# A change to a kernel

A Trainium2 kernel in Tile. Each change is traced through the code before it is run; then its result is given, and at the end why.

## The inputs

From the reference program:

~~~python
D_MODEL = 1024
BATCH = 1
SEQ = 512
DEPTH = 1
SSD_EXPAND = 2
D_INNER = SSD_EXPAND * D_MODEL
SSD_HEAD_DIM = 64
SSD_HEADS = D_INNER // SSD_HEAD_DIM
SSD_GROUPS = 8
D_STATE = 128
SSD_CONV = 4
SSD_CHUNK = 128
SSD_CONV_DIM = D_INNER + 2 * SSD_GROUPS * D_STATE
SSD_NORM_GROUP = D_INNER // SSD_GROUPS
ATTN_WINDOWS = (128, 512, 2048)
ATTN_DILATIONS = (1, 4, 16)
ATTN_N_GROUPS = 3
ATTN_HEADS_PER_GROUP = 8
ATTN_HEAD_DIM = 64
ATTN_BLOCK = 128
ATTN_WIDTH = ATTN_N_GROUPS * ATTN_HEADS_PER_GROUP * ATTN_HEAD_DIM
ATTN_OUT = ATTN_HEADS_PER_GROUP * ATTN_HEAD_DIM
D_FF = 2816
FFN_CONV = 3
EPS = 1e-6
IN_WIDTHS = (D_INNER, SSD_CONV_DIM, SSD_HEADS, ATTN_WIDTH, ATTN_WIDTH, ATTN_WIDTH, D_MODEL, D_MODEL)
IN_SPLITS = tuple(sum(IN_WIDTHS[:i + 1]) for i in range(len(IN_WIDTHS) - 1))
D_IN_PROJ = sum(IN_WIDTHS)
kernel_name = 'hybrid_ssd_dilated_attn_block'
_drawn_inputs = setup_inputs
def setup_inputs(seed: int = 0) -> dict:
    key = jax.random.key(seed)
    ks = jax.random.split(key, 20)
    f32 = jnp.float32
    def dense(k, shape, fan_in):
        return jax.random.normal(k, shape, f32) * fan_in ** -0.5
    def gain(k, shape):
        return 1.0 + 0.05 * jax.random.normal(k, shape, f32)
    x = jax.random.normal(ks[0], (BATCH, SEQ, D_MODEL), f32)
    norm1_g = gain(ks[1], (DEPTH, D_MODEL))
    w_in = dense(ks[2], (DEPTH, D_MODEL, D_IN_PROJ), D_MODEL)
    ssd_conv_w = dense(ks[3], (DEPTH, SSD_CONV, SSD_CONV_DIM), SSD_CONV)
    ssd_conv_b = 0.02 * jax.random.normal(ks[4], (DEPTH, SSD_CONV_DIM), f32)
    dt0 = jnp.exp(jax.random.uniform(ks[5], (DEPTH, SSD_HEADS), f32, math.log(1e-3), math.log(1e-1)))
    dt_bias = dt0 + jnp.log(-jnp.expm1(-dt0))
    a_log = jnp.log(jax.random.uniform(ks[6], (DEPTH, SSD_HEADS), f32, 1.0, 16.0))
    d_skip = 1.0 + 0.1 * jax.random.normal(ks[7], (DEPTH, SSD_HEADS), f32)
    ssd_norm_g = gain(ks[8], (DEPTH, D_INNER))
    w_ssd_proj = dense(ks[9], (DEPTH, D_INNER, D_MODEL), D_INNER)
    q_norm_g = gain(ks[10], (DEPTH, ATTN_HEAD_DIM))
    k_norm_g = gain(ks[11], (DEPTH, ATTN_HEAD_DIM))
    w_attn_proj = dense(ks[12], (DEPTH, ATTN_OUT, D_MODEL), ATTN_OUT)
    w_out = dense(ks[13], (DEPTH, D_MODEL, D_MODEL), D_MODEL)
    norm2_g = gain(ks[14], (DEPTH, D_MODEL))
    w_up = dense(ks[15], (DEPTH, D_MODEL, 2 * D_FF), D_MODEL)
    ffn_conv_w = dense(ks[16], (DEPTH, FFN_CONV, 2 * D_FF), FFN_CONV)
    ffn_conv_b = 0.02 * jax.random.normal(ks[17], (DEPTH, 2 * D_FF), f32)
    w_down = dense(ks[18], (DEPTH, D_FF, D_MODEL), D_FF)
    return {'x': x, 'norm1_g': norm1_g, 'w_in': w_in, 'ssd_conv_w': ssd_conv_w, 'ssd_conv_b': ssd_conv_b,
            'dt_bias': dt_bias, 'a_log': a_log, 'd_skip': d_skip, 'ssd_norm_g': ssd_norm_g,
            'w_ssd_proj': w_ssd_proj, 'q_norm_g': q_norm_g, 'k_norm_g': k_norm_g,
            'w_attn_proj': w_attn_proj, 'w_out': w_out, 'norm2_g': norm2_g, 'w_up': w_up,
            'ffn_conv_w': ffn_conv_w, 'ffn_conv_b': ffn_conv_b, 'w_down': w_down}
def setup_inputs(seed=0):
    import zlib
    import numpy as np
    out = dict(_drawn_inputs(seed))
    spreads = {}
    factors = {'ssd_conv_b': 3.782, 'q_norm_g': 8.0, 'k_norm_g': 8.0, 'ffn_conv_b': 4.343}
    for name, (base, spread) in spreads.items():
        noise = np.random.default_rng([zlib.crc32(name.encode()), seed]).standard_normal(out[name].shape)
        drawn = base * np.exp(spread * noise) if base else spread * noise
        out[name] = __import__('jax').numpy.asarray(drawn.astype(out[name].dtype))
    for name, factor in factors.items():
        out[name] = (out[name] * factor).astype(out[name].dtype)
    return out
~~~

## The kernel

This version passes the check below.

~~~python
from contextlib import ExitStack
import concourse.bass as bass
import concourse.tile as tile
from concourse import mybir
from concourse.masks import make_identity
from concourse._compat import with_exitstack
F32 = mybir.dt.float32
F32R = mybir.dt.float32r
AF = mybir.ActivationFunctionType
ALU = mybir.AluOpType
AX = mybir.AxisListType
PSUM = bass.MemoryType.PSUM
DRAM = bass.MemoryType.DRAM
P = 128
S = 512
NT = S // P
D = 1024
KD = D // P
EPS = 1e-6
NEG = -1.0e30
LAG, PVLAG, QLAG = 2, 2, 4
LW = (3, 0, 0)
COMB = 11
G0, G1, GN = (2, 1, 1, 1), (5, 2, 4, 2), (7, 2, 2)
G2W, YL = 4, 3
NL = (1, 3, 2, 1)
Z0, XS0, B0, C0, DT0 = 0, 2048, 4096, 5120, 6144
Q0, K0, V0, GS0, GA0 = 6176, 7712, 9248, 10784, 11808
DFF = 2816
NF = DFF // P
@with_exitstack
def kernel_body(
    ctx: ExitStack,
    tc: tile.TileContext,
    x, norm1_g, w_in, ssd_conv_w, ssd_conv_b, dt_bias, a_log, d_skip, ssd_norm_g,
    w_ssd_proj, q_norm_g, k_norm_g, w_attn_proj, w_out, norm2_g, w_up,
    ffn_conv_w, ffn_conv_b, w_down, out,
):
    nc = tc.nc
    x, out = x[0], out[0]
    w_in, w_ssd_proj, w_attn_proj, w_out, w_up, w_down = (
        w[0] for w in (w_in, w_ssd_proj, w_attn_proj, w_out, w_up, w_down))
    def stt(o, a, s, b, op0, op1):
        nc.vector.scalar_tensor_tensor(o, a, s, b, op0=op0, op1=op1)
    def pool(name, side="left", bufs=1):
        return tc.tile_pool(name=name, bufs=bufs, side=side, reuse_waits="tile")
    cp = ctx.enter_context(pool("const"))
    wp = ctx.enter_context(pool("weights"))
    pp = ctx.enter_context(tc.tile_pool(name="psum", bufs=1, space=PSUM))
    dp = ctx.enter_context(tc.tile_pool(name="dram", bufs=1, space=DRAM))
    def bank(tag, name):
        return pp.tile([P, 512], F32, tag=tag, name=name, bufs={"mm": 4, "tr": 2, "aux": 2}[tag])
    def chan_piece(w, c0, n, k0=0, nk=KD):
        return w[k0 * P:(k0 + nk) * P, c0:c0 + n].rearrange("(k p) c -> p k c", p=P)
    pieces = []
    for g in range(3):
        for c0 in ((V0, Q0, K0) if g < 2 else (Q0, K0, V0)):
            pieces += [chan_piece(w_in, c0 + g * 512, 512, k, 2) for k in range(0, KD, 2)]
    for g in range(8):
        pieces += [chan_piece(w_in, c, P) for c in (
            B0 + g * P, C0 + g * P, XS0 + g * 256, XS0 + g * 256 + P, Z0 + g * 256, Z0 + g * 256 + P)]
    pieces += [chan_piece(w_in, c0 + m * P, P) for c0 in (GS0, GA0) for m in range(KD)]
    pieces += [chan_piece(w_attn_proj, m * 256, 256, 0, 4) for m in range(4)]
    pieces += [chan_piece(w_ssd_proj, m * 512, 512, k, 2) for m in range(2) for k in range(0, 16, 2)]
    pieces += [chan_piece(w_out, n * 512, 512, k, 2) for n in range(2) for k in range(0, KD, 2)]
    pieces += [chan_piece(w_up, i * DFF + m * P, P) for m in range(NF) for i in range(2)]
    pieces += [chan_piece(w_down, n * 512, 512, k, 2) for n in range(2) for k in range(0, NF, 2)]
    raws, made = [], []
    used = [0]
    def load_piece():
        n = len(raws)
        raw = wp.tile([P, pieces[n].shape[1], pieces[n].shape[2]], F32, tag="raw", name=f"raw{n}", bufs=3)
        nc.sync.dma_start(raw, pieces[n])
        raws.append(raw)
    def make_piece():
        n = len(made)
        if n == len(pieces):
            return
        if n == len(raws):
            load_piece()
        raw, shape = raws[n], list(raws[n].shape)
        hi = wp.tile(shape, F32R, tag="whi", name=f"whi{n}", bufs=3)
        lo = wp.tile(shape, F32R, tag="wlo", name=f"wlo{n}", bufs=3)
        nc.scalar.copy(hi, raw)
        nc.vector.tensor_sub(lo, raw, hi.bitcast(F32))
        made.append((hi, lo))
    def prefetch(n=2):
        while len(made) < min(used[0] + n, len(pieces)):
            make_piece()
    def next_piece(ahead=1):
        i = used[0]
        used[0] += 1
        while len(made) < min(i + 1 + ahead, len(pieces)):
            make_piece()
        return made[i]
    sides = []
    def tick():
        for s in list(sides):
            if s[1] > 0:
                s[1] -= 1
                continue
            try:
                s[1] = (next(s[0]) or 1) - 1
            except StopIteration:
                sides.remove(s)
    def start(gen, wait=0):
        sides.append([gen, wait])
    def finish():
        while sides:
            tick()
    def mm_chan(ps, w, xh, xl, c=0, n=P, nk=KD, t0=0, nt=S, ticks=True, lo_first=False):
        hi, lo = w
        i, total = 0, 3 * nk
        for a, b in ((hi, xh), (lo, xh), (hi, xl)) if lo_first else ((hi, xh), (hi, xl), (lo, xh)):
            for k in range(nk):
                nc.tensor.matmul(ps[:, t0:t0 + nt], a[:, k, c:c + n], b[:, k, t0:t0 + nt],
                                 start=(i == 0), stop=(i == total - 1))
                i += 1
                if ticks and i == 12 and total > 12:
                    prefetch()
                    tick()
    ctx.enter_context(tc.manual_schedule(engines={mybir.EngineType.PE}))
    ident = cp.tile([P, P], F32, tag="ident", name="ident")
    make_identity(nc, ident)
    ones = cp.tile([P, P], F32, tag="ones", name="ones")
    nc.vector.memset(ones, 1.0)
    ones_r = cp.tile([P, 1], F32R, tag="ones_r", name="ones_r")
    nc.vector.tensor_copy(ones_r, ones[:, 0:1])
    nhalf = cp.tile([P, 1], F32, tag="nhalf", name="nhalf")
    nc.vector.memset(nhalf, -0.5)
    epsb = cp.tile([P, 1], F32, tag="epsb", name="epsb")
    nc.vector.memset(epsb, EPS)
    triu = cp.tile([P, P], F32, tag="triu", name="triu")
    nc.gpsimd.affine_select(out=triu, in_=ones, pattern=[[1, P]], compare_op=ALU.is_ge,
                            fill=0.0, base=0, channel_multiplier=-1)
    tril = cp.tile([P, P], F32, tag="tril", name="tril")
    nc.gpsimd.affine_select(out=tril, in_=ones, pattern=[[-1, P]], compare_op=ALU.is_ge,
                            fill=0.0, base=0, channel_multiplier=1)
    sc = cp.tile([P, 376], F32, tag="sc", name="sc")
    CW, CB, GS, FB, QG, DB, FW = 0, 128, 168, 192, 236, 238, 239
    qkg = sc[:, 372:374]
    dsk = cp.tile([P, 16], F32, tag="dsk", name="dsk")
    dtb = cp.tile([64, 1], F32, tag="dtb", name="dtb")
    nc.gpsimd.memset(dtb, 0.0)
    acs = cp.tile([P, NT, 32], F32, tag="acs", name="acs")
    dtt = cp.tile([P, NT, 32], F32, tag="dtt", name="dtt")
    dtd = cp.tile([P, NT, 32], F32, tag="dtd", name="dtd")
    cdec = cp.tile([P, NT, 32], F32, tag="cdec", name="cdec")
    wd2 = cp.tile([P, KD, 64], F32R, tag="wd2", name="wd2")
    scr_a = dp.tile([32, S], F32, tag="scr_a", name="scr_a")
    scr_e = dp.tile([32, S], F32, tag="scr_e", name="scr_e")
    stat = dp.tile([S, 3, 16], F32, tag="stat", name="stat")
    scr_v = dp.tile([8, S], F32, tag="scr_v", name="scr_v")
    scr_r = dp.tile([8, S], F32, tag="scr_r", name="scr_r")
    scr_f = dp.tile([24, S], F32, tag="scr_f", name="scr_f")
    comb_cm = pool("comb")
    comb = comb_cm.__enter__()
    hT_cm = pool("hT")
    hT = hT_cm.__enter__()
    hh = hT.tile([P, KD, S], F32R, tag="hh", name="hh")
    hl = hT.tile([P, KD, S], F32R, tag="hl", name="hl")
    ap_cm = pool("attn_out", side="right")
    ap = ap_cm.__enter__()
    ah = ap.tile([P, 4, S], F32R, tag="ah", name="ah")
    al = ap.tile([P, 4, S], F32R, tag="al", name="al")
    yp_cm = pool("ssd_y", side="right")
    yp = yp_cm.__enter__()
    ysb = yp.tile([P, 16, S], F32, tag="ysb", name="ysb")
    def wide(b):
        return ysb[:, b:b + 2, :].rearrange("p a b -> p (a b)")
    def rstd(ss, rs, n):
        nc.vector.tensor_scalar(ss, ss, 1.0 / n, EPS, op0=ALU.mult, op1=ALU.add)
        return nc.gpsimd.tensor_tensor(rs, ss, nhalf.broadcast_to(tuple(ss.shape)) if ss.shape[1] > 1 else nhalf, op=ALU.pow)
    def transpose_half(hn, t, half, name, oh, ol):
        ps = bank("tr", f"tr_{name}{t}_{half}")
        for k in range(4):
            kk = half * 4 + k
            nc.tensor.transpose(ps[:, k * P:(k + 1) * P], hn[:, kk * P:(kk + 1) * P], ident)
        p3 = ps.rearrange("p (k t) -> p k t", k=4)
        o = (slice(None), slice(half * 4, half * 4 + 4), slice(t * P, (t + 1) * P))
        nc.scalar.copy(oh[o], p3)
        return lambda: nc.vector.tensor_sub(ol[o], p3, oh[o].bitcast(F32))
    gbr = ysb[0:1, 14:16, :].rearrange("p a b -> p (a b)")
    nc.sync.dma_start(gbr, norm1_g)
    for t in range(NT):
        nc.sync.dma_start(wide(2 * t), x[t * P:(t + 1) * P, :])
        if t < 2:
            load_piece()
    def warm(n, name):
        ps = bank("tr", f"ps_warm{name}")
        for i in range(n):
            nc.tensor.matmul(ps[:, :P], ones, ones, start=True, stop=True)
    gb1 = []
    def gain(i):
        ps = bank("aux", f"ps_gb{i}")
        nc.tensor.matmul(ps, ones[0:1, :], gbr[:, i * 512:(i + 1) * 512], start=True, stop=True)
        gb1.append(ps)
    warm(4, "a")
    gain(0)
    gain(1)
    rs1, rest, marks = {}, {}, {}
    def first_norm(t):
        xt = wide(2 * t)
        ss = cp.tile([P, 1], F32, tag="ss", name=f"ss_{t}", bufs=4)
        rs1[t] = cp.tile([P, 1], F32, tag="rs", name=f"rs_{t}", bufs=4)
        nc.scalar.activation(wide(12), xt, AF.Square, accum_out=ss)
        marks["pow"] = rstd(ss, rs1[t], D)
    def first_scale(t, half):
        c = slice(half * 512, (half + 1) * 512)
        xt = wide(2 * t)[:, c]
        stt(xt, xt, rs1[t], gb1[half], ALU.mult, ALU.mult)
    def first_t(t, half):
        rest[t, half] = transpose_half(wide(2 * t), t, half, "x", hh, hl)
    def first_l(t, half):
        rest[t, half]()
    def params():
        r1, r2, r3, r4 = (ysb[:n, 12, i * P:(i + 1) * P] for i, n in enumerate((128, 111, 88, 44)))
        dskr = ysb[:, 13, 0:32]
        nc.sync.dma_start(r1, ssd_conv_w[0].rearrange("k (b p) -> (k b) p", p=P))
        o = 0
        for v, n in ((ssd_conv_b, 32), (norm1_g, 8), (ssd_norm_g, 16), (norm2_g, 8), (ffn_conv_b, 44)):
            nc.sync.dma_start(r2[o:o + n, :], v[0].rearrange("(b p) -> b p", p=P))
            o += n
        for j, v in enumerate((q_norm_g, k_norm_g)):
            for i in range(2):
                nc.sync.dma_start(r2[o + j:o + j + 1, i * 64:(i + 1) * 64], v)
        nc.sync.dma_start(r2[o + 2:o + 3, 0:32], dt_bias)
        nc.sync.dma_start(r3, ffn_conv_w[0, 0:2].rearrange("k (b p) -> (k b) p", p=P))
        nc.sync.dma_start(r4, ffn_conv_w[0, 2].rearrange("(b p) -> b p", p=P))
        nc.sync.dma_start(dskr, d_skip[0].partition_broadcast(P))
        yield 3
        ps = bank("tr", "ps_sc")
        o = 0
        for r, n in ((r1, 128), (r2, 111), (r3, 88), (r4, 44)):
            nc.tensor.transpose(ps[:, o:o + n], r, ident[:n, :n])
            o += n
        nc.vector.tensor_copy(sc[:, :371], ps[:, :371])
        with tc.issue_after(marks["pow"].ins):
            nc.gpsimd.tensor_scalar(qkg[:, 0:1], sc[:, QG:QG + 1], 0.125, None, op0=ALU.mult)
            nc.gpsimd.tensor_copy(qkg[:, 1:2], sc[:, QG + 1:QG + 2])
            nc.gpsimd.tensor_copy(dtb[0:32], sc[0:32, DB:DB + 1])
            for i in range(2):
                c = slice(i * 64, (i + 1) * 64)
                nc.gpsimd.tensor_copy(dsk[c, :], dskr[c].rearrange("p (b i) -> p i b", i=2)[:, i, :])
    def time_steps():
        def small(i):
            return ysb[:, 13, i * P:(i + 1) * P] if i < 4 else ysb[:, 15, (i - 4) * P:(i - 3) * P]
        wdt = ysb[:, 14, 0:256].rearrange("p (k c) -> p k c", k=KD)
        nc.sync.dma_start(wdt, chan_piece(w_in, DT0, 32))
        abc = cp.tile([P, 32], F32, tag="abc", name="abc")
        nc.sync.dma_start(abc, a_log[0].partition_broadcast(P))
        yield 8
        with tc.issue_after(marks["pow"].ins):
            nc.gpsimd.tensor_copy(wd2[:, :, 0:32], wdt)
            nc.gpsimd.tensor_sub(wd2[:, :, 32:64], wdt, wd2[:, :, 0:32].bitcast(F32))
        with tc.issue_after(marks["v"].ins):
            nc.scalar.activation(abc, abc, AF.Exp)
        yield 1
        ps = bank("aux", "ps_dt")
        for i, h in enumerate((hh, hl)):
            for k in range(KD):
                nc.tensor.matmul(ps[:64, :], wd2[:, k, :], h[:, k, :],
                                 start=(i == 0 and k == 0), stop=(i == 1 and k == KD - 1))
        dtr = ysb[0:64, 12, :]
        nc.scalar.activation(dtr, ps[:64, :], AF.Identity, bias=dtb, scale=1.0)
        yield 1
        ps = bank("aux", "ps_dtT")
        for c in range(NT):
            nc.tensor.transpose(ps[:, c * 64:(c + 1) * 64], dtr[:, c * P:(c + 1) * P], ident[:64, :64])
        v, e, r, s_, s2, h = (small(i) for i in range(6))
        dt4 = ps[:, :256].rearrange("p (c i h) -> p i c h", c=NT, i=2)
        v3 = v.rearrange("p (c h) -> p c h", c=NT)
        nc.vector.tensor_copy(v3, dt4[:, 1])
        nc.vector.tensor_add(v3, v3, dt4[:, 0])
        stt(e, v, -1.0, v, ALU.mult, ALU.max)
        nc.scalar.activation(e, e, AF.Exp, scale=-1.0)
        yield 1
        nc.vector.tensor_scalar(r, e, 2.0, None, op0=ALU.add)
        nc.vector.reciprocal(r, r)
        nc.vector.tensor_mul(s_, e, r)
        nc.vector.tensor_mul(s2, s_, s_)
        nc.vector.tensor_scalar(h, s2, 1.0 / 17, None, op0=ALU.mult)
        yield 1
        for d in (15, 13, 11, 9, 7, 5, 3):
            stt(h, h, 1.0 / d, s2, ALU.add, ALU.mult)
        stt(h, h, 1.0, s_, ALU.add, ALU.mult)
        yield 1
        nc.vector.tensor_scalar(v, v, 0.0, None, op0=ALU.max)
        dt2 = dtt.rearrange("p c h -> p (c h)")
        stt(dt2, h, 2.0, v, ALU.mult, ALU.add)
        av = small(6)
        stt(av.rearrange("p (c h) -> p c h", c=NT), dtt, -1.0, abc.unsqueeze(1).broadcast_to((P, NT, 32)),
            ALU.mult, ALU.mult)
        yield 1
        ps = bank("aux", "ps_acs")
        nc.tensor.matmul(ps[:, 0:P], triu, av, start=True, stop=True)
        nc.tensor.matmul(ps[:, P:2 * P], ones, av, start=True, stop=True)
        acs2 = acs.rearrange("p c h -> p (c h)")
        nc.vector.tensor_copy(acs2, ps[:, 0:P])
        nc.scalar.activation(cdec.rearrange("p c h -> p (c h)"), ps[:, P:2 * P], AF.Exp)
        dd, ea = small(1), small(2)
        nc.vector.tensor_sub(dd, ps[:, P:2 * P], acs2)
        nc.vector.tensor_scalar(dd, dd, 0.0, None, op0=ALU.min)
        nc.scalar.activation(dd, dd, AF.Exp)
        nc.vector.tensor_mul(dtd.rearrange("p c h -> p (c h)"), dt2, dd)
        nc.scalar.activation(ea, acs2, AF.Exp)
        yield 2
        ps = bank("aux", "ps_acsT")
        nc.tensor.transpose(ps[:, 0:P], acs2, ident)
        nc.tensor.transpose(ps[:, P:2 * P], ea, ident)
        at = ysb[:, 14, 256:512].rearrange("p (j l) -> p j l", j=2)
        nc.vector.tensor_copy(at, ps[:, :2 * P].rearrange("p (j l) -> p j l", j=2))
        for j, scr in enumerate((scr_a, scr_e)):
            for c in range(NT):
                nc.sync.dma_start(scr[:, c * P:(c + 1) * P], at[c * 32:(c + 1) * 32, j, :])
    start(params(), 1)
    start(time_steps(), 6)
    aa_cm = pool("attn_a", side="right")
    aa = aa_cm.__enter__()
    ab_cm = pool("attn_b", side="right")
    ab = ab_cm.__enter__()
    mneg = aa.tile([P, 3, P], F32, tag="mneg", name="mneg")
    def masks():
        for j, src in enumerate((triu, tril)):
            nc.vector.tensor_scalar(mneg[:, j, :], src, -NEG, NEG, op0=ALU.mult, op1=ALU.add)
        res4 = aa.tile([P, 4], F32, tag="res4", name="res4")
        nc.vector.reduce_sum(res4, ident.rearrange("p (a b) -> p b a", b=4), axis=AX.X)
        nc.vector.tensor_mul(mneg[:, 2, :].rearrange("p (a b) -> p a b", b=4),
                             tril.rearrange("p (a b) -> p a b", b=4),
                             res4.unsqueeze(1).broadcast_to((P, 32, 4)))
        nc.vector.tensor_scalar(mneg[:, 2, :], mneg[:, 2, :], -NEG, NEG, op0=ALU.mult, op1=ALU.add)
        yield 1
    start(masks(), 3)
    kz = aa.tile([P, 4, 2, S], F32, tag="kz", name="kz")
    nc.gpsimd.memset(kz[64:128, :, 0, :], 0.0)
    nc.gpsimd.memset(kz[0:64, :, 1, :], 0.0)
    vts = [(aa, ab)[i].tile([P, NT, 512], F32, tag=f"vt{i}", name=f"vt{i}") for i in range(2)]
    qts = [(aa, ab)[i].tile([P, 4, S], F32, tag=f"qt{i}", name=f"qt{i}") for i in range(2)]
    sts = [comb.tile([P, NT, 2, 8], F32, tag=f"st{g}", name=f"st{g}") for g in range(3)]
    def tok(g, k, b, h):
        if g == 0:
            return h[:, k, b * P:(b + 1) * P]
        return h[:, k, :].rearrange("p (i q) -> p q i", q=4)[:, b, :]
    def proj_tok(g, name, fin, first=False):
        pss = [bank("mm", f"ps_{name}{b}") for b in range(NT)]
        def part(b, kq, w):
            for j, (w, xx) in enumerate(((w[0], hh), (w[0], hl), (w[1], hh))):
                for k in range(2):
                    nc.tensor.matmul(pss[b], tok(g, kq * 2 + k, b, xx), w[:, k, :],
                                     start=(kq == 0 and j == 0 and k == 0),
                                     stop=(kq == 3 and j == 2 and k == 1))
        if first:
            used[0] = 2
            with tc.manual_schedule(engines={mybir.EngineType.DVE, mybir.EngineType.Activation}):
                first_norm(0)
                warm(3, "b")
                first_scale(0, 0)
                make_piece()
                first_norm(1)
                first_t(0, 0)
                warm(2, "c")
                first_scale(0, 1)
                first_l(0, 0)
                part(0, 0, made[0])
                first_scale(1, 0)
                make_piece()
                first_norm(2)
                first_t(1, 0)
                first_scale(2, 0)
                first_norm(3)
                part(0, 1, made[1])
                first_l(1, 0)
                first_t(2, 0)
                first_scale(3, 0)
                part(1, 0, made[0])
                part(1, 1, made[1])
                first_t(0, 1)
                first_l(2, 0)
                first_t(3, 0)
                first_scale(1, 1)
                part(2, 0, made[0])
                part(2, 1, made[1])
                first_l(3, 0)
                first_l(0, 1)
                first_t(1, 1)
                first_scale(2, 1)
                make_piece()
                part(3, 0, made[0])
                first_scale(3, 1)
                first_l(1, 1)
                part(3, 1, made[1])
                first_t(2, 1)
                part(0, 2, made[2])
                first_t(3, 1)
                first_l(2, 1)
                part(1, 2, made[2])
                first_l(3, 1)
                make_piece()
                part(2, 2, made[2])
                part(3, 2, made[2])
                used[0] = 3
        for kq in range(3 if first else 0, 4):
            w = next_piece()
            for b in range(NT):
                part(b, kq, w)
                if kq == 3:
                    fin(b, pss[b])
                if b == 1:
                    prefetch()
                if b % 2:
                    tick()
    def norm_heads(which, g, b, ps):
        nm = f"{which}_{g}_{b}"
        qr = ab.tile([P, 512], F32, tag="qr", name=f"qr{nm}", bufs=4)
        nc.scalar.copy(qr, ps)
        sq = ab.tile([P, 512], F32, tag="qsq", name=f"qsq{nm}", bufs=1)
        nc.scalar.activation(sq, qr, AF.Square)
        ss = ab.tile([P, 8], F32, tag="qss", name=f"qss{nm}", bufs=4)
        nc.vector.reduce_sum(ss, sq.rearrange("p (h d) -> p h d", h=8), axis=AX.X)
        rs = ab.tile([P, 8], F32, tag="qrs", name=f"qrs{nm}", bufs=4)
        rstd(ss, rs, 64)
        def later():
            q3 = qr.rearrange("p (h d) -> p h d", h=8)
            nc.vector.tensor_mul(q3, q3, rs.unsqueeze(2).broadcast_to((P, 8, 64)))
            yield 1
            ps = bank("tr", f"ps_tq{nm}")
            for j in range(4):
                nc.tensor.transpose(ps[:, j * P:(j + 1) * P], qr[:, j * P:(j + 1) * P], ident)
            p3 = ps.rearrange("p (j t) -> p j t", j=4)
            bs = slice(b * P, (b + 1) * P)
            if which == 0:
                nc.scalar.activation(qts[g % 2][:, :, bs], p3, AF.Copy, scale=qkg[:, 0:1])
            else:
                nc.scalar.activation(kz[0:64, :, 0, bs], p3[0:64], AF.Copy, scale=qkg[0:64, 1:2])
                nc.vector.tensor_scalar(kz[64:128, :, 1, bs], p3[64:128], qkg[64:128, 1:2], None, op0=ALU.mult)
        start(later(), QLAG)
    pv = {}
    def chain(g, j, b, nb):
        nm = f"{g}_{j}_{b}"
        qt, vt, st = qts[g % 2], vts[g % 2], sts[g]
        nk = 2 if (g == 0 and b > 0) else 1
        n = nk * P
        k0 = (b - nk + 1) * P
        w = nb * 2 * n
        ps = bank("aux", f"ps_s{nm}")
        for i in range(nb):
            nc.tensor.matmul(ps[:, i * 2 * n:(i + 1) * 2 * n], qt[:, j, (b + i) * P:(b + i + 1) * P],
                             kz[:, j, :, k0 + i * P:k0 + i * P + n], start=True, stop=True)
        s = aa.tile([P, 512], F32, tag="s", name=f"s{nm}", bufs=3)
        s3 = s[:, :w].rearrange("p (r k) -> p r k", k=n)
        mk = mneg[:, 2] if g == 2 else mneg[:, 2 - nk:2].rearrange("p a k -> p (a k)")
        nc.vector.tensor_add(s3, ps[:, :w].rearrange("p (r k) -> p r k", k=n),
                             mk.unsqueeze(1).broadcast_to((P, 2 * nb, n)))
        nc.vector.reduce_max(st[:, b:b + nb, 0, 2 * j:2 * j + 2], s3.rearrange("p (b h) k -> p b h k", h=2),
                             axis=AX.X, negate=True)
        for i in range(nb):
            for h in range(2):
                nc.scalar.activation(s3[:, 2 * i + h], s3[:, 2 * i + h], AF.Exp, bias=st[:, b + i, 0, 2 * j + h:2 * j + h + 1],
                                     accum_out=st[:, b + i, 1, 2 * j + h:2 * j + h + 1])
        yield LAG
        pst = bank("tr", f"ps_pt{nm}")
        for o in range(0, w, P):
            nc.tensor.transpose(pst[:, o:o + P], s[:, o:o + P], ident)
        pt = aa.tile([P, 512], F32, tag="pt", name=f"pt{nm}", bufs=3)
        nc.scalar.copy(pt[:, :w], pst[:, :w])
        yield PVLAG
        if b == 0:
            pv[g, j] = bank("aux", f"ps_pv{g}_{j}")
        pso = pv[g, j]
        for i in range(nb):
            for h in range(2):
                for kb in range(nk):
                    o = ((i * 2 + h) * nk + kb) * P
                    nc.tensor.matmul(pso[h * 64:(h + 1) * 64, (b + i) * P:(b + i + 1) * P],
                                     vt[:, b + i - nk + 1 + kb, (2 * j + h) * 64:(2 * j + h + 1) * 64],
                                     pt[:, o:o + P], start=(kb == 0), stop=(kb == nk - 1))
        if b + nb == NT:
            o = ysb[:, 4 + 4 * g + j, :]
            if g == 0:
                nc.vector.tensor_copy(o, pso)
            else:
                nc.vector.tensor_copy(o.rearrange("p (i q) -> p q i", q=4), pso.rearrange("p (q i) -> p q i", q=4))
            if j == 3:
                for c in range(NT):
                    dst = (stat[c * P:(c + 1) * P, g, :] if g == 0 else
                           stat.rearrange("(i q) g s -> q i g s", q=4)[c, :, g, :])
                    nc.sync.dma_start(dst, st[:, c].rearrange("p a h -> p (a h)"))
                if g == 2:
                    start(combine(), COMB)
    def launch(g):
        nb = 1 if g == 0 else 2
        for j in range(4):
            for b in range(0, NT, nb):
                start(chain(g, j, b, nb))
                yield 1
    def combine():
        st = comb.tile([P, NT, 3, 2, 8], F32, tag="cst", name="cst")
        nc.sync.dma_start(st, stat.rearrange("(t p) g (a h) -> p t g a h", p=P, a=2))
        yield 1
        mx = comb.tile([P, NT, 8], F32, tag="mx", name="mx")
        nc.vector.tensor_tensor(mx, st[:, :, 0, 0, :], st[:, :, 1, 0, :], op=ALU.min)
        nc.vector.tensor_tensor(mx, mx, st[:, :, 2, 0, :], op=ALU.min)
        f = comb.tile([P, NT, 3, 8], F32, tag="f", name="f")
        for g in range(3):
            nc.vector.tensor_sub(f[:, :, g, :], mx, st[:, :, g, 0, :])
        nc.scalar.activation(f, f, AF.Exp)
        den = comb.tile([P, NT, 8], F32, tag="den", name="den")
        tmp = comb.tile([P, NT, 3, 8], F32, tag="tmp", name="tmp")
        for g in range(3):
            nc.vector.tensor_mul(tmp[:, :, g, :], f[:, :, g, :], st[:, :, g, 1, :])
        nc.vector.tensor_add(den, tmp[:, :, 0, :], tmp[:, :, 1, :])
        nc.vector.tensor_add(den, den, tmp[:, :, 2, :])
        nc.vector.reciprocal(den, den)
        for g in range(3):
            nc.vector.tensor_mul(f[:, :, g, :], f[:, :, g, :], den)
        yield 2
        ps = bank("tr", "ps_fT")
        for t in range(NT):
            nc.tensor.transpose(ps[:24, t * P:(t + 1) * P], f[:, t].rearrange("p g h -> p (g h)"), ident)
        ft = comb.tile([24, S], F32, tag="ft", name="ft")
        nc.vector.tensor_copy(ft, ps[:24, :])
        nc.sync.dma_start(scr_f, ft)
        yield 2
        fbs = {}
        def load(j, g):
            fbs[j, g] = comb.tile([P, S], F32, tag="fb", name=f"fb{j}_{g}", bufs=3)
            for i in range(2):
                r = g * 8 + 2 * j + i
                nc.sync.dma_start(fbs[j, g][i * 64:(i + 1) * 64, :], scr_f[r, :].partition_broadcast(64))
        for g in range(3):
            load(0, g)
        yield 2
        for j in range(4):
            acc = ysb[:, 4 + j, :]
            for g in range(3):
                num = ysb[:, 4 + 4 * g + j, :]
                nc.vector.tensor_mul(num, num, fbs[j, g])
                if g > 0:
                    nc.vector.tensor_add(acc, acc, num)
                if j < 3:
                    load(j + 1, g)
            nc.scalar.copy(ah[:, j, :], acc)
            yield 1
            nc.vector.tensor_sub(al[:, j, :], acc, ah[:, j, :].bitcast(F32))
            yield 1
    for g in range(3):
        def keep_v(b, ps):
            marks["v"] = nc.scalar.copy(vts[g % 2][:, b, :], ps)
        def proj_v():
            proj_tok(g, f"v{g}_", keep_v, g == 0)
        if g < 2:
            proj_v()
        for which in (0, 1):
            proj_tok(g, f"qk{which}{g}_", lambda b, ps: norm_heads(which, g, b, ps))
        start(launch(g), QLAG + LW[g])
        if g == 2:
            proj_v()
    sa_cm = pool("ssd_a")
    late = {}
    def conv4(ps, blk, acc):
        nc.scalar.activation(acc, ps, AF.Identity, bias=sc[:, CB + blk:CB + blk + 1],
                             scale=sc[:, CW + 96 + blk:CW + 97 + blk])
        for sh in (1, 2, 3):
            i = CW + (3 - sh) * 32 + blk
            stt(acc[:, sh:], ps[:, :S - sh], sc[:, i:i + 1], acc[:, sh:], ALU.mult, ALU.add)
    decay = {}
    def load_decay(g):
        if g < 8:
            hs = slice(4 * g, 4 * g + 4)
            bc = late["b"].tile([P, 4, S], F32, tag="bc", name=f"bc_{g}", bufs=2)
            nc.sync.dma_start(bc, scr_a[hs, :].partition_broadcast(P))
            eb = late["b"].tile([P, 2, S], F32, tag="eb", name=f"eb_{g}", bufs=2)
            for i in range(2):
                nc.sync.dma_start(eb[i * 64:(i + 1) * 64],
                                  scr_e[hs, :].rearrange("(b i) l -> i b l", i=2)[i].partition_broadcast(64))
            decay[g] = bc, eb
    def ssd_side(g, bct, xst, zs, at):
        sp = late["b"]
        def T(tag, shape, bufs=1):
            return sp.tile(shape, F32, tag=tag, name=f"{tag}_{g}", bufs=bufs)
        hs = slice(4 * g, 4 * g + 4)
        mt, eb = decay[g]
        m4 = mt.rearrange("p h (c l) -> p h c l", c=NT)
        nc.vector.tensor_sub(m4, acs[:, :, hs].rearrange("p c h -> p h c").unsqueeze(3).broadcast_to((P, 4, NT, P)), m4)
        yield 1
        nc.scalar.activation(mt, mt, AF.Relu)
        nc.scalar.activation(mt, mt, AF.Exp, scale=-1.0)
        yield at["cb"]
        cbm = T("cbm", [P, NT, P])
        ps = bank("aux", f"ps_cb{g}")
        for c in range(NT):
            cs = slice(c * P, (c + 1) * P)
            nc.tensor.matmul(ps[:, cs], bct[:, 0, cs], bct[:, 1, cs], start=True, stop=True)
        nc.vector.tensor_mul(cbm, ps.rearrange("p (c l) -> p c l", c=NT),
                             triu.unsqueeze(1).broadcast_to((P, NT, P)))
        btok = T("btok", [P, 3, P])
        ps = bank("tr", f"ps_bt{g}")
        for c in range(3):
            nc.tensor.transpose(ps[:, c * P:(c + 1) * P], bct[:, 0, c * P:(c + 1) * P], ident)
        nc.scalar.copy(btok.rearrange("p c n -> p (c n)"), ps[:, :3 * P])
        yield 1
        nc.vector.tensor_mul(m4, m4, cbm.unsqueeze(1).broadcast_to((P, 4, NT, P)))
        yield at["x"]
        xdt = T("xdt", [P, NT, 4, 64])
        xdc = T("xdc", [P, 3, 4, 64])
        for hf in range(2):
            ps = bank("tr", f"ps_xt{g}_{hf}")
            for c in range(2):
                for j in range(2):
                    o = c * 256 + j * P
                    t0 = (2 * hf + c) * P
                    nc.tensor.transpose(ps[:, o:o + P], xst[:, j, t0:t0 + P], ident)
            p4 = ps.rearrange("p (c h d) -> p c h d", c=2, h=4)
            cc = slice(2 * hf, 2 * hf + 2)
            nc.vector.tensor_mul(xdt[:, cc], p4, dtt[:, cc, hs].unsqueeze(3).broadcast_to((P, 2, 4, 64)))
            n = 2 - hf
            cc = slice(2 * hf, 2 * hf + n)
            nc.vector.tensor_mul(xdc[:, cc], p4[:, :n], dtd[:, cc, hs].unsqueeze(3).broadcast_to((P, n, 4, 64)))
            yield 1
        prev = T("prev", [P, 3, 4, 64])
        pst = [bank("aux", f"ps_st{g}_{i}") for i in range(2)]
        sts = [pst[c // 2][:, c % 2 * 256:c % 2 * 256 + 256] for c in range(3)]
        for c in range(3):
            nc.tensor.matmul(sts[c], btok[:, c, :], xdc[:, c].rearrange("p h d -> p (h d)"),
                             start=True, stop=True)
        for c in range(3):
            p3 = sts[c].rearrange("p (h d) -> p h d", h=4)
            if c == 0:
                nc.vector.tensor_copy(prev[:, 0], p3)
            else:
                nc.vector.tensor_mul(prev[:, c], prev[:, c - 1],
                                     cdec[:, c, hs].unsqueeze(2).broadcast_to((P, 4, 64)))
                nc.vector.tensor_add(prev[:, c], prev[:, c], p3)
        yield at["y"]
        sq = T("sq", [P, 2, S])
        for j in range(2):
            b = 2 * g + j
            y = ysb[:, b, :]
            psy = bank("aux", f"ps_y{g}_{j}")
            for c in range(NT):
                cs = slice(c * P, (c + 1) * P)
                for i in range(2):
                    nc.tensor.matmul(psy[i * 64:(i + 1) * 64, cs], xdt[:, c, 2 * j + i, :],
                                     mt[:, 2 * j + i, cs], start=True, stop=True)
            pso = bank("aux", f"ps_o{g}_{j}")
            for c in range(1, NT):
                cs = slice(c * P, (c + 1) * P)
                nc.tensor.matmul(pso[:, cs], prev[:, c - 1, 2 * j:2 * j + 2, :].rearrange("p h d -> p (h d)"),
                                 bct[:, 1, cs], start=True, stop=True)
            stt(y, xst[:, j, :], dsk[:, b:b + 1], psy, ALU.mult, ALU.add)
            nc.vector.tensor_mul(sq[:, j, P:], pso[:, P:], eb[:, j, P:])
            nc.vector.tensor_add(y[:, P:], y[:, P:], sq[:, j, P:])
            nc.vector.tensor_mul(y, y, zs[:, j, :])
            nc.scalar.activation(sq[:, j, :], y, AF.Square)
            yield YL - j
        load_decay(g + 2)
        nc.gpsimd.tensor_add(sq[:, 0, :], sq[:, 0, :], sq[:, 1, :])
        yield NL[0]
        sr = sp.tile([P, 2, S], F32R, tag="sr", name=f"sr_{g}", bufs=1)
        nc.scalar.copy(sr[:, 0, :], sq[:, 0, :])
        nc.gpsimd.tensor_sub(sr[:, 1, :], sq[:, 0, :], sr[:, 0, :].bitcast(F32))
        yield NL[1]
        ps = bank("aux", f"ps_n{g}")
        nc.tensor.matmul(ps[0:1, :], ones_r, sr[:, 0, :], start=True, stop=False)
        nc.tensor.matmul(ps[0:1, :], ones_r, sr[:, 1, :], start=False, stop=True)
        vv = T("vv", [1, S])
        nc.scalar.activation(vv, ps[0:1, :], AF.Identity, bias=epsb[0:1], scale=1.0 / 256)
        nc.sync.dma_start(scr_v[g], vv)
        yield NL[2]
        rv = T("rv", [P, NT], 2)
        nc.sync.dma_start(rv, scr_v[g].rearrange("(p c) -> p c", c=NT))
        yield NL[3]
        nc.gpsimd.tensor_tensor(rv, rv, nhalf.broadcast_to((P, NT)), op=ALU.pow)
        nc.sync.dma_start(scr_r[g].rearrange("(p c) -> p c", c=NT), rv)
    def silus(*tiles):
        for o in tiles:
            nc.scalar.activation(o, o, AF.Silu)
        yield 1
    normal = dict(zip(("cb", "x", "y"), GN))
    tiles = {}
    def branch_tiles(g):
        tiles[g] = [late["a"].tile([P, 2, S], F32, tag=t, name=f"{t}_{g}", bufs=2) for t in ("bct", "xst", "zs")]
        return tiles[g]
    for g in range(8):
        if g > 1:
            branch_tiles(g)
        if g > 1:
            start(ssd_side(g, *tiles[g], normal), G2W if g == 2 else 0)
        banks = []
        for i in range(6):
            w = next_piece()
            banks.append(bank("mm", f"ps_ssd{g}_{i}"))
            mm_chan(banks[i], w, hh, hl)
            if (g, i) == (0, 1):
                ab_cm.__exit__(None, None, None)
                late["a"] = sa_cm.__enter__()
                branch_tiles(0)
            if (g, i) != (0, 0):
                bct, xst, zs = tiles[g]
                for k in ((0, 1) if (g, i) == (0, 1) else (i,)):
                    if k < 2:
                        conv4(banks[k], 16 + 8 * k + g, bct[:, k, :])
                    elif k < 4:
                        conv4(banks[k], 2 * g + k - 2, xst[:, k - 2, :])
                    else:
                        nc.scalar.copy(zs[:, k - 4, :], banks[k])
            if i % 2 and g > 0:
                start(silus(tiles[g][i // 2]), 1)
            tick()
            if (g, i) == (0, 4):
                assert not any(s[0].__name__ in ("chain", "launch") for s in sides)
                aa_cm.__exit__(None, None, None)
                sb_cm = pool("ssd_b", side="right")
                late["b"] = sb_cm.__enter__()
                load_decay(0)
                load_decay(1)
                start(ssd_side(0, *tiles[0], dict(zip(("cb", "x", "y"), G0))), G0[3])
            if (g, i) == (0, 5):
                start(ssd_side(1, *branch_tiles(1), dict(zip(("cb", "x", "y"), G1))), G1[3])
                start(silus(*tiles[0]), 1)
    def gate(m, o):
        w = next_piece()
        ps = bank("mm", f"ps_gate{m}")
        mm_chan(ps, w, hh, hl)
        nc.scalar.activation(o, ps, AF.Sigmoid)
        tick()
    early = [late["a"].tile([P, 2, S], F32, tag=t, name=f"{t}_gate", bufs=2) for t in ("bct", "xst", "zs")]
    for m in range(6):
        gate(m, early[m // 2][:, m % 2, :])
    finish()
    sb_cm.__exit__(None, None, None)
    gp_cm = pool("gates", side="right")
    gp = gp_cm.__enter__()
    gt = gp.tile([P, 16, S], F32, tag="gt", name="gt")
    for i in range(3):
        nc.gpsimd.tensor_copy(gt[:, 2 * i:2 * i + 2, :], early[i])
    sa_cm.__exit__(None, None, None)
    for m in range(6, 16):
        if m < 14:
            g = m - 6
            rr = gp.tile([P, S], F32, tag="rr", name=f"rr{g}", bufs=2)
            nc.sync.dma_start(rr, scr_r[g].partition_broadcast(P))
            for b in (2 * g, 2 * g + 1):
                stt(ysb[:, b, :], ysb[:, b, :], sc[:, GS + b:GS + b + 1], rr, ALU.mult, ALU.mult)
        gate(m, gt[:, m, :])
    for m2 in range(4):
        w = next_piece()
        for j in range(2):
            m = 2 * m2 + j
            ps = bank("mm", f"ps_ap{m}")
            mm_chan(ps, w, ah, al, c=j * P, nk=4)
            nc.vector.tensor_mul(gt[:, 8 + m, :], gt[:, 8 + m, :], ps)
    hT_cm.__exit__(None, None, None)
    comb_cm.__exit__(None, None, None)
    mp_cm = pool("merged")
    mp = mp_cm.__enter__()
    mh = mp.tile([P, KD, S], F32R, tag="mh", name="mh")
    ml = mp.tile([P, KD, S], F32R, tag="ml", name="ml")
    with pool("ysplit") as sp:
        splits = {}
        def split_y(n):
            if n not in splits and n < 16:
                splits[n] = []
                for k in range(2):
                    b = (n % 8) * 2 + k
                    yh = sp.tile([P, S], F32R, tag="yh", name=f"yh{n}_{k}", bufs=6)
                    yl = sp.tile([P, S], F32R, tag="yl", name=f"yl{n}_{k}", bufs=6)
                    nc.scalar.copy(yh, ysb[:, b, :])
                    nc.vector.tensor_sub(yl, ysb[:, b, :], yh.bitcast(F32))
                    splits[n].append((yh, yl))
            return splits.get(n)
        for m4 in range(2):
            pss = [bank("mm", f"ps_sp{m4}_{j}") for j in range(4)]
            for k2 in range(8):
                hi, lo = next_piece()
                ys = split_y(8 * m4 + k2)
                split_y(8 * m4 + k2 + 1)
                for j in range(4):
                    if j == 2:
                        prefetch()
                    cs = slice(j * P, (j + 1) * P)
                    for i, (w, xi) in enumerate(((hi, 0), (hi, 1), (lo, 0))):
                        for k in range(2):
                            nc.tensor.matmul(pss[j], w[:, k, cs], ys[k][xi],
                                             start=(k2 == 0 and i == 0 and k == 0),
                                             stop=(k2 == 7 and i == 2 and k == 1))
            for j in range(4):
                m = m4 * 4 + j
                nc.vector.tensor_mul(gt[:, m, :], gt[:, m, :], pss[j])
                nc.vector.tensor_add(gt[:, m, :], gt[:, m, :], gt[:, 8 + m, :])
                nc.scalar.copy(mh[:, m, :], gt[:, m, :])
                nc.vector.tensor_sub(ml[:, m, :], gt[:, m, :], mh[:, m, :].bitcast(F32))
    gp_cm.__exit__(None, None, None)
    yp_cm.__exit__(None, None, None)
    ap_cm.__exit__(None, None, None)
    x1_cm = pool("x1", side="right")
    x1p = x1_cm.__enter__()
    x1 = x1p.tile([P, NT, D], F32, tag="x1", name="x1")
    h2h = x1p.tile([P, KD, S], F32R, tag="h2h", name="h2h")
    h2l = x1p.tile([P, KD, S], F32R, tag="h2l", name="h2l")
    nc.sync.dma_start(x1, x.rearrange("(t p) d -> p t d", p=P))
    def mm_tok(xh, xl, nk, name, fin, last):
        pss = [bank("mm", f"ps_{name}{b}") for b in range(NT)]
        def part(b, k0, w):
            for j, (ww, xx) in enumerate(((w[0], xh), (w[0], xl), (w[1], xh))):
                for k in range(2):
                    nc.tensor.matmul(pss[b], xx[:, k0 + k, b * P:(b + 1) * P], ww[:, k, :],
                                     start=(k0 == 0 and j == 0 and k == 0),
                                     stop=(k0 == nk - 2 and j == 2 and k == 1))
        for k0 in range(0, nk - 2 * last, 2):
            w = next_piece()
            for b in range(NT):
                part(b, k0, w)
                if b == 1:
                    prefetch()
        ws = [next_piece(0) for i in range(last)]
        def ending(b):
            for i, w in enumerate(ws):
                part(b, nk - 2 * last + 2 * i, w)
            return pss[b]
        if fin is None:
            return ending
        prefetch(1)
        for b in range(NT):
            fin(b, ending(b))
    np_cm = pool("norm2", side="right")
    n2 = np_cm.__enter__()
    gb2 = n2.tile([P, D], F32, tag="gb2", name="gb2")
    nc.sync.dma_start(gb2, norm2_g[0].partition_broadcast(P))
    sums = n2.tile([P, NT, 2], F32, tag="sums", name="sums")
    def add_x1(nh, b, ps):
        cs = slice(nh * 512, (nh + 1) * 512)
        nc.vector.tensor_add(x1[:, b, cs], x1[:, b, cs], ps)
        junk = n2.tile([P, 512], F32, tag="junk", name=f"junk{nh}_{b}", bufs=2)
        nc.scalar.activation(junk, x1[:, b, cs], AF.Square, accum_out=sums[:, b, nh:nh + 1])
    rs2, hn2, rest2 = {}, {}, {}
    def second_norm(b):
        ss = n2.tile([P, 1], F32, tag="ss2", name=f"ss2_{b}", bufs=4)
        rs2[b] = n2.tile([P, 1], F32, tag="rs2", name=f"rs2_{b}", bufs=4)
        nc.vector.tensor_add(ss, sums[:, b, 0:1], sums[:, b, 1:2])
        rstd(ss, rs2[b], D)
        hn2[b] = n2.tile([P, D], F32, tag="hn", name=f"hn{b}", bufs=2)
    def second_scale(b, half):
        c = slice(half * 512, (half + 1) * 512)
        stt(hn2[b][:, c], x1[:, b, c], rs2[b], gb2[:, c], ALU.mult, ALU.mult)
    def second_t(b):
        for half in range(2):
            rest2[b, half] = transpose_half(hn2[b], b, half, "h", h2h, h2l)
    mm_tok(mh, ml, KD, "wo0_", lambda b, ps: add_x1(0, b, ps), 1)
    ending = mm_tok(mh, ml, KD, "wo1_", None, 2)
    with tc.manual_schedule(engines={mybir.EngineType.DVE, mybir.EngineType.Activation}):
        prefetch(1)
        add_x1(1, 0, ending(0))
        second_norm(0)
        second_scale(0, 0)
        add_x1(1, 1, ending(1))
        second_scale(0, 1)
        second_norm(1)
        second_scale(1, 0)
        ps = ending(2)
        second_t(0)
        add_x1(1, 2, ps)
        second_scale(1, 1)
        second_norm(2)
        rest2[0, 0]()
        rest2[0, 1]()
        second_scale(2, 0)
        ps = ending(3)
        second_t(1)
        add_x1(1, 3, ps)
        second_scale(2, 1)
        rest2[1, 0]()
        rest2[1, 1]()
        second_norm(3)
        up0 = [bank("mm", f"ps_u0_{i}") for i in range(2)]
        wu = [next_piece()]
        mm_chan(up0[0], wu[0], h2h, h2l, nt=256, ticks=False, lo_first=True)
        second_scale(3, 0)
        second_scale(3, 1)
        second_t(2)
        wu.append(next_piece(0))
        rest2[2, 0]()
        rest2[2, 1]()
        mm_chan(up0[1], wu[1], h2h, h2l, nt=256, ticks=False)
        prefetch(1)
        second_t(3)
        rest2[3, 0]()
        rest2[3, 1]()
        for i in range(2):
            mm_chan(up0[i], wu[i], h2h, h2l, t0=256, nt=256, ticks=False, lo_first=True)
    ff_cm = pool("ffn")
    act_cm = pool("act")
    def conv3(ps, blk, name):
        acc = late["f"].tile([P, S], F32, tag="facc", name=f"facc{name}", bufs=3)
        nc.scalar.activation(acc, ps, AF.Identity, bias=sc[:, FB + blk:FB + blk + 1],
                             scale=sc[:, FW + 88 + blk:FW + 89 + blk])
        for sh in (1, 2):
            i = FW + (2 - sh) * 44 + blk
            stt(acc[:, sh:], ps[:, :S - sh], sc[:, i:i + 1], acc[:, sh:], ALU.mult, ALU.add)
        return acc
    for m in range(NF):
        blocks = up0 if m == 0 else [bank("mm", f"ps_u{m}_{i}") for i in range(2)]
        if m == 0:
            np_cm.__exit__(None, None, None)
            mp_cm.__exit__(None, None, None)
            late["f"] = ff_cm.__enter__()
            late["act"] = act_cm.__enter__()
            act_h = late["act"].tile([P, NF, S], F32R, tag="acth", name="acth")
            act_l = late["act"].tile([P, NF, S], F32R, tag="actl", name="actl")
        for i in range(2):
            if m > 0:
                mm_chan(blocks[i], next_piece(), h2h, h2l)
            acc = conv3(blocks[i], m + NF * i, f"{m}_{i}")
            if i == 0:
                nc.scalar.activation(acc, acc, AF.Silu)
                gate_acc = acc
            else:
                nc.vector.tensor_mul(acc, acc, gate_acc)
                nc.scalar.copy(act_h[:, m, :], acc)
                nc.vector.tensor_sub(act_l[:, m, :], acc, act_h[:, m, :].bitcast(F32))
    def store(nh):
        def fin(b, ps):
            cs = slice(nh * 512, (nh + 1) * 512)
            nc.vector.tensor_add(x1[:, b, cs], x1[:, b, cs], ps)
            nc.sync.dma_start(out[b * P:(b + 1) * P, cs], x1[:, b, cs])
        return fin
    for nh in range(2):
        mm_tok(act_h, act_l, NF, f"wd{nh}_", store(nh), 2)
    act_cm.__exit__(None, None, None)
    ff_cm.__exit__(None, None, None)
    x1_cm.__exit__(None, None, None)
_INS = ['x', 'norm1_g', 'w_in', 'ssd_conv_w', 'ssd_conv_b', 'dt_bias', 'a_log', 'd_skip', 'ssd_norm_g',
        'w_ssd_proj', 'q_norm_g', 'k_norm_g', 'w_attn_proj', 'w_out', 'norm2_g', 'w_up',
        'ffn_conv_w', 'ffn_conv_b', 'w_down']
_OUTS = [((1, 512, 1024), 'float32')]
def kernel(**inputs):
    import numpy as _np
    import concourse.bacc as _bacc
    import concourse.tile as _tile
    from concourse import mybir as _mybir
    from concourse.bass_utils import run_bass_kernel_spmd as _run
    nc = _bacc.Bacc("TRN2", target_bir_lowering=False, num_devices=1)
    arrays, args = {}, []
    for name in _INS:
        a = _np.ascontiguousarray(inputs[name])
        arrays[f"in_{name}_dram"] = a
        args.append(nc.dram_tensor(f"in_{name}_dram", a.shape, _mybir.dt.from_np(a.dtype), kind="ExternalInput").ap())
    for i, (shape, dtype) in enumerate(_OUTS):
        dt = _mybir.dt.from_np(_np.dtype(dtype))
        args.append(nc.dram_tensor(f"out_{i}_dram", shape, dt, kind="ExternalOutput").ap())
    with _tile.TileContext(nc) as tc:
        kernel_body(tc, *args)
    r = _run(nc, [arrays], core_ids=[0])
    return r.results[0]["out_0_dram"]
~~~

## The check

Each version is built for the chip and then run in the instruction-level simulator with its race detector on. The run must end, and the outputs must be finite and agree with the reference within bounds. A version can fail by a data race, a semaphore race, a deadlock, NaN or inf, wrong values, a read of memory that it has not written, or a refusal by the build. The simulator fills memory that was never written with NaN and refuses most reads of bytes that still belong to an earlier tile. Tile gives a tile its slot at its first write; tiles of one tag take their slots in the order in which the code first writes them, while other ready work may be reordered; a deadlock over slots is found when the kernel is built. The race detector takes semaphore waits and drains, with what follows from them, as order. Queue order serves between TensorE's matmuls and transposes, except in the row-tile case below; on another engine it does not order a compute instruction's write after an earlier compute instruction's read, whatever the distance. It also counts as data races, when nothing orders them, two engines on one PSUM bank and 32-partition quadrant, reads included; two matmuls from different row tiles of one tiling mode into one bank and quadrant; and two Pool instructions in which different Q7 cores both read or both write the same 16 partitions, the cores being counted from each operand's start partition. A wait on an engine's compute instruction covers its earlier compute instructions. Most reads of SBUF or PSUM bytes last written under another tensor's name are refused, padding included.

## Change 1, to the kernel above

~~~diff
--- before.py
+++ after.py
@@ -63,6 +63,7 @@
     pieces += [chan_piece(w_attn_proj, m * 256, 256, 0, 4) for m in range(4)]
     pieces += [chan_piece(w_ssd_proj, m * 512, 512, k, 2) for m in range(2) for k in range(0, 16, 2)]
     pieces += [chan_piece(w_out, n * 512, 512, k, 2) for n in range(2) for k in range(0, KD, 2)]
+    first_up = len(pieces)
     pieces += [chan_piece(w_up, i * DFF + m * P, P) for m in range(NF) for i in range(2)]
     pieces += [chan_piece(w_down, n * 512, 512, k, 2) for n in range(2) for k in range(0, NF, 2)]
     raws, made = [], []
@@ -76,6 +77,18 @@
         n = len(made)
         if n == len(pieces):
             return
+        if n >= first_up:
+            src = pieces[n]
+            def part(i):
+                tag = ("whi", "wlo", "raw")[(2 * (n - first_up) + i) % 3]
+                t = wp.tile(list(src.shape), F32 if tag == "raw" else F32R, tag=tag, name=f"{tag}{n}", bufs=3)
+                return t.bitcast(F32R) if tag == "raw" else t
+            hi, lo = part(0), part(1)
+            nc.gpsimd.dma_start(hi, src)
+            nc.scalar.mul(lo, hi.bitcast(F32), -1.0)
+            nc.gpsimd.dma_start(lo, src, accum_op=ALU.add)
+            made.append((hi, lo))
+            return
         if n == len(raws):
             load_piece()
         raw, shape = raws[n], list(raws[n].shape)
@@ -85,6 +98,8 @@
         nc.vector.tensor_sub(lo, raw, hi.bitcast(F32))
         made.append((hi, lo))
     def prefetch(n=2):
+        if used[0] >= first_up:
+            n += 1
         while len(made) < min(used[0] + n, len(pieces)):
             make_piece()
     def next_piece(ahead=1):
~~~

### Trace

**Step 1. The hunks, in diff order.**
- Hunk 1: `first_up = len(pieces)`, placed before the `w_up` pieces. Call it F. It only records an index.
- Hunk 2: for `n >= first_up`, `make_piece` takes two tiles from tags `whi`, `wlo`, `raw` in rotation (3 slots each). A raw-tag tile is bitcast to F32R. A Pool-queue DMA fills `hi`, ScalarE writes `lo = -hi`, and an accumulating Pool-queue DMA adds `src` to `lo`. The raw load and the VectorE subtract vanish for these pieces.
- Hunk 3: `prefetch` adds one to `n` once `used[0] >= first_up`.

**Step 2. Shapes and space.** A `w_up` piece is [128, 8, 128], 4096 bytes per partition. A `w_down` piece is [128, 2, 512], also 4096 bytes. `raw`, `whi` and `wlo` already hold [P, 2, 512] and [P, 4, 256] tiles of 4096 bytes. No tag grows and `bufs=3` stays, so space is unchanged.

**Step 3. Operands of the new instructions.** Is a casting DMA legal on this queue? `nc.gpsimd.dma_start(hi, src)` goes from F32 to F32R. The Trainium skill's page "DMA: Bandwidth & Descriptors" says that a float32r destination always casts, and that cast and accumulate belong to the DMAs issued from GpSimd. Both new DMAs are on that queue. Whether accumulate and cast may be joined in one DMA, and how the result is rounded to F32R, the Trainium skill does not say. `nc.scalar.mul(lo, hi.bitcast(F32), -1.0)` reads and writes SBUF on ScalarE, which is legal. This leaves a numerical and legality doubt, without a line that shows a fault.

**Step 4. Order inside one new piece.** Could the accumulate overtake the negation? `hi` is written by DMA, read by ScalarE, and `lo` is written by ScalarE before the accumulating DMA touches it. All are tile accesses, so Tile places the waits. The accumulate's read-modify-write has no other writer on those bytes, because the only earlier one, `scalar.mul`, is waited for. Every byte of `lo` is written before it is read. No race is visible.

**Step 5. Rotation in steady state.** With m = n - F, tile positions 2m and 2m+1 take tags by position mod 3:
- m=0: whi, wlo
- m=1: raw, whi
- m=2: wlo, raw
- m=3: whi, wlo

Position q reuses the slot of position q-9. In `mm_chan` for piece i, `used` is i+1 and `prefetch()` now makes pieces through i+3. The last position, 2(i-F)+7, needs position 2(i-F)-2, which is the `hi` of piece i-1. Its matmuls are already ahead on PE. The middle trips are sound.

At the end of `wd0_`, let j be the last piece of the loop. The loop's `prefetch` makes j+3, the two `next_piece(0)` calls leave `used` at j+3, and `prefetch(1)` makes through j+4. That piece's `lo` needs the `hi` of j, finished before the endings. This too is sound. At the end of `wd1_`, `min(..., len(pieces))` stops the count.

**Step 6. The seam between the two schemes.** `w_out` gives 8 pieces, F-8 to F-1, and `wo1_` uses F-4 to F-1 with `last=2`. Its loop is `range(0, 4, 2)`, pieces F-4 and F-3. At F-3, `used` = F-2, so `prefetch()` still has n = 2 and makes through F-1: `len(made)` = F. Then `ws = [next_piece(0) for i in range(last)]` takes F-2 and F-1, and `used` becomes F. Nothing further is made.

Next comes `prefetch(1)` inside `manual_schedule(engines={DVE, Activation})`. Now `used[0] >= first_up` holds, so n becomes 2 and the target is F+2. Both F and F+1 are made here. Before the change only F was made.

**Step 7. Which slots do F and F+1 need?** The whi tiles in code order are F-3, F-2, F-1, F (`hi`), F+1 (`lo`).
- F's `hi` takes the slot of F-3's `hi`, and F's `lo` takes F-3's wlo slot. The matmuls of F-3 precede the endings on PE, so both free up.
- F+1's `hi` is raw-tag and takes the slot of raw F-3, whose readers were its `copy` and `tensor_sub`. It is free.
- F+1's `lo` is whi-tag and needs the slot of F-2's `hi`, which is `ws[0]`.

The last readers of `ws[0]` are `part(b, nk - 2 * last + 2 * i, w)` in `ending(0)` to `ending(3)`. The slot therefore frees only after `ending(3)`.

**Step 8. Can `ending(3)` run before F+1's first write of `lo`?** That first write is `nc.scalar.mul(lo, ...)`, on Activation. Activation is in the manual schedule, so its code order holds: this `mul` stands in front of the `Square` in `add_x1(1, 0, ...)`.

PE is manual throughout, and its order is `ending(0)`, `ending(1)`, `ending(2)`, the transposes of `second_t(0)`, `ending(3)`. The transposes read `hn2[0]`, which `second_scale(0, half)` writes from `rs2[0]`. That comes through `rstd` from `sums[:, 0, 1:2]`, the `accum_out` of the blocked `Square`.

The chain closes:
- the `mul` of F+1 waits for `ending(3)`;
- `ending(3)` stands behind `second_t(0)` on PE;
- `second_t(0)` waits for `rs2[0]`, which waits for the `Square`;
- the `Square` stands behind the `mul` on ScalarE.

**Step 9. Is there an exit from the cycle?** The old code made F alone here, whose whi slot was F-3's, so it had no such wait. A different free slot does not help: the three whi slots hold F-2, F-1 and F, and F is first consumed by `mm_chan(up0[0], ...)`, still later on PE. Another engine cannot take the write, since `nc.scalar` names it. Tag order also forbids a later whi tile from standing in. The cycle has no exit.

**Step 10. Weighing.** The slot cycle is certain on every schedule, because both PE and Activation are pinned there. It should surface while the kernel is being built and scheduled, before any value is computed. A refusal of the accumulating cast DMA would be met earlier still, but no line or rule shows one. F32R rounding by the DMA would matter only if the kernel ran. The forecast is a deadlock over the whi slot of piece F+1.

Verdict before the run: it deadlocks (chance of passing: 4 in 100).

### Result

The version deadlocked.

~~~text
DeadlockException: Deadlock detected!
Tile wlo130_6868 (needed by I-6870, InstDMACopy from kernel.py::87) is waiting for a slot of tag 'wlo' of pool 'weights' (bufs=3); all of that tag's slots are held by wlo126_6627, wlo127_6657, wlo128_6675.
Tile whi129_6680 (needed by I-6682, InstActivation from kernel.py::88) is waiting for a slot of tag 'whi' of pool 'weights' (bufs=3); all of that tag's slots are held by whi126_6626, whi127_6656, whi128_6674.
If the tiles on a line above must be live at the same time, raise bufs= for their tag or give some of them another tag.
  line 966, in kernel: with _tile.TileContext(nc) as tc:
~~~

## Trying a fix

Steps 6 to 8 found this. F is 128: `whi129` is the `lo` of F+1, and its InstActivation waits for `whi126`, read by `ending(3)`. `wlo130` waits on `wlo126`, held by the same endings. The early bump at `used[0] == first_up` must go.

~~~diff
--- before.py
+++ after.py
@@ -99,5 +99,5 @@
         made.append((hi, lo))
     def prefetch(n=2):
-        if used[0] >= first_up:
+        if used[0] > first_up:
             n += 1
         while len(made) < min(used[0] + n, len(pieces)):
~~~

The first `prefetch(1)` then makes 128 alone. Piece 129 comes from `next_piece()` after `add_x1(1, 3, ps)`, so its `mul` stands behind what `ending(3)` needs. The later `prefetch(1)` makes 130 and 131, whose slots come from raw126, wlo126, whi127 and wlo127, all free after `ending(3)`. The deeper prefetch stays elsewhere. The remaining risk is hidden so far: the rounding of the casting and accumulating DMAs. Chance of passing: 82 in 100.

The patched version passed the check.

The patched version passed the check, which confirms the cause; it was not run on a chip. The patch cures the fault for the check and adds no wait. It gives up the extra piece at the one `prefetch` call where `used[0]` equals `first_up`; the two-DMA scheme and the deeper prefetch stay in every later call. The code shows no other place to mend. The rounding in the new DMAs is tested only within the check's bounds.

## Why change 1 failed

The deciding rule: a slot is reusable only after its tile's last reader, and pinned engines keep code order. Before the change, the `prefetch(1)` at the head of the `manual_schedule` block made one piece alone, whose slots came from three pieces back. Its matmuls precede `ending(0)` on PE, and the readers of its `raw` tile are the `copy` and the `tensor_sub` issued before the block, so no write there waited for an ending.

On a chip. The build stops while the instructions are being ordered, so no program exists and nothing reaches a chip.

The trace in hindsight. The forecast was right, and Steps 6 to 8 decided it. The trace did not name the `wlo` line of the message, which is a consequence of the same endings.

Step 3's doubt about joining cast and accumulate in one DMA is settled for the build and the simulator, since the patched version keeps both DMAs. The deeper prefetch of Step 5 also stands there, in the middle trips and at the ends of `wd0_` and `wd1_`, and it passed.

To carry over. When a change deepens prefetch or moves tiles to other tags, work out for each call inside a `manual_schedule` block which earlier tile's slot the new tile takes. Then check that this tile's last reader does not depend on an instruction placed behind the new tile's first write on a pinned engine.
